# A change to a kernel

A Trainium2 kernel in raw Bass. Each change is traced through the code before it is run; then its result is given, and at the end why.

## The inputs

From the reference program:

~~~python
D_MODEL = 1024
BATCH = 1
SEQ = 512
DEPTH = 1
DEC_BATCH = 1
DEC_SEQ = 64
PAST_LEN = 256
CHUNK = 64
GLA_HEADS = 4
GLA_DK = 64
GLA_DV = 128
GLA_LOWRANK = 16
GLA_TAU = 16.0
GLA_BLOCK = 16
ATT_HEADS = 8
ATT_KV_HEADS = 2
ATT_HD = 64
IDX_HEADS = 4
IDX_DIM = 64
TOPK_MAX = 256
D_FF = 2816
EPS = 1e-6
GLA_QK = GLA_HEADS * GLA_DK
GLA_V = GLA_HEADS * GLA_DV
ATT_Q = ATT_HEADS * ATT_HD
ATT_KV = ATT_KV_HEADS * ATT_HD
MIX_WIDTH = GLA_V + ATT_Q
IN_WIDTH = 2 * GLA_QK + GLA_V + GLA_LOWRANK + GLA_V + ATT_Q + 2 * ATT_KV + IDX_HEADS * IDX_DIM + IDX_DIM + IDX_HEADS
kernel_name = 'hybrid_gla_dsa_macaron_stream_step'
_drawn_inputs = setup_inputs
def setup_inputs(seed: int = 0) -> dict:
    key = jax.random.key(seed)
    ks = iter(jax.random.split(key, 40))
    f32 = jnp.float32
    def nrm(shape, scale):
        return jax.random.normal(next(ks), shape, f32) * scale
    def gain(shape):
        return 1.0 + 0.02 * jax.random.normal(next(ks), shape, f32)
    D = D_MODEL
    return {
        'x_prompt': nrm((BATCH, SEQ, D), 1.0),
        'x_sample': nrm((DEC_BATCH, DEC_SEQ, D), 1.0),
        'c_prompt': nrm((BATCH, D), 1.0),
        'c_sample': nrm((DEC_BATCH, D), 1.0),
        'cache_k': nrm((DEPTH, DEC_BATCH, PAST_LEN, ATT_KV_HEADS, ATT_HD), 1.0),
        'cache_v': nrm((DEPTH, DEC_BATCH, PAST_LEN, ATT_KV_HEADS, ATT_HD), 1.0),
        'cache_idx_k': nrm((DEPTH, DEC_BATCH, PAST_LEN, IDX_DIM), 1.0),
        'state_gla': nrm((DEPTH, DEC_BATCH, GLA_HEADS, GLA_DK, GLA_DV), 0.5),
        'w_ada': nrm((DEPTH, D, 9 * D), 0.5 * D ** -0.5),
        'b_ada': nrm((DEPTH, 9 * D), 0.02),
        'g_ffn1': gain((DEPTH, D)),
        'w1_gate': nrm((DEPTH, D, D_FF), D ** -0.5),
        'w1_up': nrm((DEPTH, D, D_FF), D ** -0.5),
        'w1_down': nrm((DEPTH, D_FF, D), D_FF ** -0.5),
        'g_mix': gain((DEPTH, D)),
        'w_in': nrm((DEPTH, D, IN_WIDTH), D ** -0.5),
        'w_a2': nrm((DEPTH, GLA_LOWRANK, GLA_QK), GLA_LOWRANK ** -0.5),
        'b_a': nrm((DEPTH, GLA_QK), 0.1),
        'g_gla': gain((DEPTH, GLA_DV)),
        'g_q': gain((DEPTH, ATT_HD)),
        'g_k': gain((DEPTH, ATT_HD)),
        'w_out': nrm((DEPTH, MIX_WIDTH, D), MIX_WIDTH ** -0.5),
        'g_ffn2': gain((DEPTH, D)),
        'w2_gate': nrm((DEPTH, D, D_FF), D ** -0.5),
        'w2_up': nrm((DEPTH, D, D_FF), D ** -0.5),
        'w2_down': nrm((DEPTH, D_FF, D), D_FF ** -0.5),
        'g_out': gain((DEPTH, D)),
    }
def setup_inputs(seed=0):
    import zlib
    import numpy as np
    out = dict(_drawn_inputs(seed))
    spreads = {}
    factors = {'cache_k': 23.844,
     'state_gla': 3.783,
     'g_ffn1': 8.0,
     'g_gla': 179.603,
     'g_q': 200.0,
     'g_k': 25.048,
     'g_ffn2': 22.531,
     'g_out': 21.742,
     'cache_v': 8.0,
     'cache_idx_k': 6.005}
    for name, (base, spread) in spreads.items():
        noise = np.random.default_rng([zlib.crc32(name.encode()), seed]).standard_normal(out[name].shape)
        drawn = base * np.exp(spread * noise) if base else spread * noise
        out[name] = __import__('jax').numpy.asarray(drawn.astype(out[name].dtype))
    for name, factor in factors.items():
        out[name] = (out[name] * factor).astype(out[name].dtype)
    return out
~~~

## The kernel

This version passes the check below. Parts that the changes do not touch are left out, as marked.

~~~python
from contextlib import ExitStack
import numpy as np
import concourse.bass as bass
from concourse import mybir
ALU = mybir.AluOpType
ACT = mybir.ActivationFunctionType
F32 = mybir.dt.float32
F32R = mybir.dt.float32r
I32 = mybir.dt.int32
P = 128
D = 1024
KD = D // P
DFF = 2816
NF = DFF // P
NPROMPT = 512
NSAMPLE = 64
T = NPROMPT + NSAMPLE
HALF = T // 2
PAST = 256
LSAMPLE = PAST + NSAMPLE
CREDIT = 2
LAG = 4
SPARE = 2
GLA_HEADS, GLA_DK, GLA_DV, LOWRANK, GBLOCK = 4, 64, 128, 16, 16
# ... lines 25 to 35 left out
NZ = 22
# ... lines 37 to 45 left out
NCONST = sum(w for _, w in CONST_AT.values())
def program(nc, I, O):
    with ExitStack() as ctx:
        at = [-(-nc.sbuf_base // 64) * 64]
        def place(name, shape, dt=F32, offset=None):
            size = 4 * int(np.prod(shape[1:]))
            if offset is None:
                offset = at[0]
                at[0] += -(-size // 32) * 32
            return nc.alloc_sbuf_tensor_at(name, list(shape), dt, offset=offset)
        x = place("x", [P, KD, T])
        mod = place("mod", [P, 9 * KD, 2])
# ... lines 58 to 62 left out
        ones = place("ones", [P, P])
        sumsq = place("sumsq", [P, T])
        rstd = place("rstd", [P, T])
        tmp_a = place("tmp_a", [P, 2, T])
        tmp_b = place("tmp_b", [P, 2, T])
        cond_at = at[0]
        cond_all = place("cond_all", [P, 2, D])
# ... lines 70 to 73 left out
        ada = place("ada", [P, 2, D])
        h_at = at[0]
        h_hi = place("h_hi", [P, KD, T], F32R)
        h_lo = place("h_lo", [P, KD, T], F32R)
        g_at = at[0]
        g_hi = place("g_hi", [P, NF, T], F32R)
        g_lo = place("g_lo", [P, NF, T], F32R)
# ... lines 81 to 90 stand in the diff
        at[0] = g_at
        z = place("z", [P, NZ, T])
        const = place("const", [P, NCONST])
        score = place("score", [P, 4, 512])
# ... lines 95 to 100 left out
        w_a2 = place("w_a2", [LOWRANK, 2 * P])
# ... lines 102 to 110 left out
        after = at[0]
# ... lines 112 to 127 left out
        def c(name, rows=P):
            a, w = CONST_AT[name]
            return const[0:rows, a:a + w]
# ... lines 131 to 137 left out
        acc = ctx.enter_context(nc.psum_tensor("acc", [P, 4, 512], F32))
        aux = ctx.enter_context(nc.psum_tensor("aux", [P, 4, 512], F32))
        def sem(name):
            return ctx.enter_context(nc.semaphore(name))
        def accumulator(b):
            return acc[:, 2 * b:2 * b + 2, 0:HALF]
        def wide(b):
            return aux[:, 2 * b:2 * b + 2, 0:HALF]
        unused_products = aux[:, 2:4, :]
        scaled_x = tmp_a[:, 0, :], tmp_a[:, 1, :], sumsq[:, :]
# ... lines 148 to 156 stand in the diff
        cond_ready, cond_all_ready, start_sum, ada_step, ada_kept = (
            sem(n) for n in ("cond_ready", "cond_all_ready", "start_sum", "ada_step", "ada_kept"))
        mod_ready, shift_ready = sem("mod_ready"), sem("shift_ready")
        consts_ready, sq_ready, sumsq_ready, ss_ready, rms_ready, rstd_ready, scaled, shifted, h_ready = (
            sem(n) for n in ("consts_ready", "sq_ready", "sumsq_ready", "ss_ready", "rms_ready", "rstd_ready",
                             "scaled", "shifted", "h_ready"))
        silu_ready, g_full, g_rounded, g_ready, x_part, x_added, square_made = (
            sem(n) for n in ("silu_ready", "g_full", "g_rounded", "g_ready", "x_part", "x_added", "square_made"))
        z_ready, mix_rounded, mix_ready = sem("z_ready"), sem("mix_rounded"), sem("mix_ready")
        iw_made, iw_ready, logit_made, relu_ready, logit_used = (
            sem(n) for n in ("iw_made", "iw_ready", "logit_made", "relu_ready", "logit_used"))
        top_found, top_taken, tick = sem("top_found"), sem("top_taken"), sem("tick")
        za_made, log_ready, decay_ready, exp_ready, gla_in_ready = (
            sem(n) for n in ("za_made", "log_ready", "decay_ready", "exp_ready", "gla_in_ready"))
        qk_sq, qk_ss, qk_rms, qk_rstd, qk_wide, qk_ready = (
            sem(n) for n in ("qk_sq", "qk_ss", "qk_rms", "qk_rstd", "qk_wide", "qk_ready"))
        v_turned, v_ready = sem("v_turned"), sem("v_ready")
        tok_made, tok_ready, block_ready, attn_made, attn_ready, u_made, s_ready, inter_made, o_ready, s_first = (
            sem(n) for n in ("tok_made", "tok_ready", "block_ready", "attn_made", "attn_ready", "u_made",
                             "s_ready", "inter_made", "o_ready", "s_first"))
        o_within, attn_zero, q_zero, q_apart = sem("o_within"), sem("attn_zero"), sem("q_zero"), sem("q_apart")
        gla_sq, gla_ss, gla_ss_kept, gla_rms, gla_rstd, gla_wide = (
            sem(n) for n in ("gla_sq", "gla_ss", "gla_ss_kept", "gla_rms", "gla_rstd", "gla_wide"))
        s_made, s_biased, p_exp, p_ready, pT_made, pT_ready, pv_made, att_ready = (
            sem(n) for n in ("s_made", "s_biased", "p_exp", "p_ready", "pT_made", "pT_ready", "pv_made",
                             "att_ready"))
        y_ready, y_gained, y_pool_ready = sem("y_ready"), sem("y_gained"), sem("y_pool_ready")
        Y_POOL, Y_VECTOR = (1, 3, 6), (0, 2, 4, 5, 7)
        stored, y_stored = sem("stored"), sem("y_stored")
        act_step, vec_step = sem("act_step"), sem("vec_step")
        FFN1, DOWN1, Z0, WOUT, FFN2, DOWN2 = np.cumsum([0, 2 * NF, 4 * KD, NZ, KD, 2 * NF]).tolist()
# ... lines 188 to 200 left out
        def _(sp):
            def load(u, slot, source, nk=KD):
                sp.wait_ge(split, u + 1)
                sp.dma_start(raw[:, slot, 0:nk, :], source.rearrange("p (k n) -> p k n", k=nk)).then_inc(raw_in[slot], 16)
# ... lines 205 to 211 stand in the diff
                    load(f * 2 + first, 0, w_gate[f])
                    load(f * 2 + (first + 1), 1, w_up[f])
                    if n == 1:
                        load_pair(f)
# ... lines 216 to 218 left out
                with sp.Fori(0, KD // 4) as i:
                    for j in range(2):
                        load_down(i, j)
                        if n == 1:
                            load_pair(i * 2 + (NF + j))
                with sp.Fori(KD // 4, KD // 2) as i:
# ... lines 225 to 250 stand in the diff
                for j in range(2):
                    load(i * 2 + (Z0 + j), j, I["w_in"][i * 2 + j])
                load_pair(i + (NF + KD // 2))
            sp.wait_ge(used, Z0 + CREDIT)
            for dst, name in ((const[:, :], "const"), (small[:, 0:6], "small"), (w_a2[:, :], "w_a2"),
                              (kT_sample[:, 0:PAST], "cache_kT"), (ikT_sample[:, 0:PAST], "cache_ikT"),
                              (v_sample[:, 0:2, :], "cache_v"), (state_in[:, :, :], "state")):
                sp.dma_start(dst, I[name]).then_inc(mixer_in, 16)
            with sp.Fori(2, NZ // 2) as i:
                for j in range(2):
                    load(i * 2 + (Z0 + j), j, I["w_in"][i * 2 + j])
            for j in range(2):
                load(WOUT + j, j, I["w_out"][j])
            sp.wait_ge(v_ready, 2)
            sp.dma_start(O["ikT"], z[0:HD, IK, :]).then_inc(stored, 16)
            sp.dma_start(O["vT"], z[:, AV, :]).then_inc(stored, 16)
            sp.wait_ge(qk_ready, 5)
            sp.dma_start(O["kT"], z[:, AK, :]).then_inc(stored, 16)
            sp.wait_ge(s_ready, NPROMPT // GBLOCK)
            sp.dma_start(O["state_prompt"], state[:, :, (NPROMPT // GBLOCK) % 9, :]).then_inc(stored, 16)
            sp.wait_ge(s_ready, STEPS)
            sp.dma_start(O["state_sample"], state[:, :, (STEPS + 1) % 9, :]).then_inc(stored, 16)
# ... lines 273 to 276 left out
            for k in range(KD):
                if k in Y_POOL:
                    sp.wait_ge(y_pool_ready, Y_POOL.index(k) + 1)
                else:
                    sp.wait_ge(y_ready, Y_VECTOR.index(k) + 1)
                sp.dma_start(O["yT"][:, k, :], y[:, k, :]).then_inc(y_stored, 16)
            sp.wait_ge(y_stored, 16 * KD)
            sp.wait_ge(stored, 16 * 5)
        @block.gpsimd
        def _(pool):
            pool.sem_inc(split, CREDIT)
            pool.memset(ones[:, :], 1.0).then_inc(consts_ready, 1)
# ... lines 289 to 314 left out
            pool.wait_ge(z_ready, NZ + SPARE)
            pool.wait_ge(split, WOUT + 2 + CREDIT)
# ... lines 317 to 319 left out
            for i, (t0, nt, _, _) in enumerate(TILES):
                for half in range(nt // (4 * GBLOCK)):
                    blocks = slice(4 * half, 4 * half + 4)
                    pool.wait_ge(tok_ready, i + 1)
                    if i:
                        pool.wait_ge(u_made, 8 * i - 4 + 4 * half)
                    pool.tensor_tensor(
# ... lines 327 to 329 left out
                        ALU.mult).then_inc(block_ready, 1)
# ... lines 331 to 341 left out
            for n, k in enumerate(Y_POOL):
                pool.wait_ge(y_gained, n + 1)
                pool.tensor_tensor(y[:, k, :], y[:, k, :], rstd[:, :], ALU.mult).then_inc(y_pool_ready, 1)
        @block.scalar
        def _(act):
            steps = [0]
            for s in (z_ready, silu_ready):
                act.sem_inc(s, SPARE)
            def settle(ins):
                steps[0] += 1
                ins.then_inc(act_step, 1)
                act.wait_ge(act_step, steps[0])
            def round_unit(n, u, slot, nk=KD):
                act.wait_ge(raw_in[slot], n)
                act.wait_ge(used, u + 1)
                act.activation(w_hi[:, slot, 0:nk, :], raw[:, slot, 0:nk, :], ACT.Copy).then_inc(rounded, 1)
            def round_next(u, slot, nk=KD):
                round_unit(16 * (u // 2 + 1), u, slot, nk)
            def rms(n):
                for half in range(2):
                    act.wait_ge(ss_ready, 2 * n + half + 1)
                    act.activation(rstd[:, HALF * half:HALF * (half + 1)], aux[:, half, 0:HALF], ACT.Sqrt, bias=eps,
                                   scale=1.0 / D).then_inc(rms_ready, 1)
            def norm(n, shift_at):
                act.preload_act_table(ACT.Sqrt)
                rms(n)
                if n:
# ... lines 369 to 375 stand in the diff
                    act.wait_ge(scaled, KD * n + k + 1)
                    for s, cols in enumerate((slice(0, NPROMPT), slice(NPROMPT, T))):
                        ins = act.activation(h_hi[:, k, cols], scaled_x[k % 3][:, cols], ACT.Identity,
                                             bias=mod[:, shift_at + k, s:s + 1])
                    ins.then_inc(shifted, 1)
            def ffn(n, first, down_first, next_size):
                done = NF * (n - 1)
                def silu(f):
                    act.wait_ge(used, f * 2 + (first + 1 + CREDIT))
                    act.wait_ge(g_full, f + (done + SPARE))
                    act.activation(halves(tmp_a[:, 0, :]), accumulator(0), ACT.Silu).then_inc(silu_ready, 1)
                act.preload_act_table(ACT.Silu)
# ... lines 388 to 397 left out
                    for q in range(8):
                        round_unit(i * 64 + (8 * down_first + 16 * (q // 2) + 32), i * 8 + (down_first + 2 + q), q % 2,
                                   DOWN_PARTS[q % 2][1])
                for q in range(6):
# ... lines 402 to 417 stand in the diff
                for j in range(2):
                    round_unit(i * 16 + (8 * Z0 + 32), i * 2 + (Z0 + 2 + j), j)
                    act.wait_ge(used, i * 2 + (Z0 + j + 1 + CREDIT))
                    act.activation(halves(z[:, bass.ds(i * 2 + j, 1), :].rearrange("p o n -> p (o n)")), accumulator(j),
# ... lines 422 to 425 left out
            act.activation(iw[:, 0:3, :], aux[:, 0, 0:96].rearrange("p (i n) -> p i n", i=3), ACT.Copy,
                           scale=(IDX_HEADS * HD) ** -0.5)
            act.activation(iw[0:NSAMPLE, 3, :], aux[0:NSAMPLE, 0, 96:128], ACT.Copy,
                           scale=(IDX_HEADS * HD) ** -0.5).then_inc(iw_ready, 1)
            for m in range(4 * IDX_HEADS):
# ... lines 431 to 434 left out
                act.activation(tmp_a[0:nq, m % 2, 0:nk], aux[0:nq, 1 + m % 3, 0:nk], ACT.Relu).then_inc(relu_ready, 1)
# ... lines 436 to 457 left out
            act.activation(v_prompt[:, :, :], aux[:, 0, :].rearrange("p (i n) -> p i n", i=4), ACT.Copy).then_inc(v_ready, 1)
            act.activation(v_sample[0:NSAMPLE, 2, :], aux[0:NSAMPLE, 1, 0:P], ACT.Copy).then_inc(v_ready, 1)
# ... lines 460 to 468 left out
            def turned_tile(i):
# ... lines 470 to 476 left out
                act.activation(k_tok[0:nt, :], acc[0:nt, 1, 0:2 * P], ACT.Copy).then_inc(tok_ready, 1)
# ... lines 478 to 484 left out
            def gla_step(n):
# ... lines 486 to 492 left out
                if (b == 6 and i) or n == STEPS + 3:
# ... lines 494 to 496 left out
                    act.activation(rstd[0:4, t0:t0 + nt], acc[0:4, 1, 2 * P:2 * P + nt], ACT.Copy).then_inc(gla_ss_kept, 1)
            def turned(m):
# ... lines 499 to 507 left out
                act.activation(probs_t[:, 0:full, r, 0:nq], src[:, 0:full, 0:nq], ACT.Copy).then_inc(pT_ready, 1)
            def gathered(g):
# ... lines 510 to 513 left out
                act.activation(z[rows, AQ:AQ + 4, t0:t0 + nq],
                               aux[rows, 2, :].rearrange("p (r q) -> p r q", r=4)[:, :, 0:nq], ACT.Copy).then_inc(att_ready, 1)
            turned_tile(0)
            act.preload_act_table(ACT.Exp)
            for r in range(2):
                rows = slice(GLA_DK * r, GLA_DK * (r + 1))
                act.activation(q_half[rows, :, r, :], z[rows, GQ:GQ + 2, :], ACT.Copy).then_inc(q_apart, 1)
            for m in range(SLOTS + 1):
# ... lines 522 to 536 left out
                if m == SLOTS:
                    for k in range(GLA_HEADS):
                        act.wait_ge(gla_in_ready, 2 + 2 * (k + 1))
                        act.activation(h_hi[:, k, :], z[:, GV + k, :], ACT.Copy).then_inc(mix_rounded, 1)
            act.wait_ge(att_ready, len(TILES) * KV_HEADS)
            for k in range(4, KD):
                act.activation(h_hi[:, k, :], z[:, AQ + k - 4, :], ACT.Copy).then_inc(mix_rounded, 1)
# ... lines 544 to 550 left out
            for k in Y_POOL:
                act.activation(y[:, k, :], x[:, k, :], ACT.Copy, scale=gains[:, 3, k:k + 1]).then_inc(y_gained, 1)
        @block.tensor
        def _(pe):
            pe.sem_inc(used, CREDIT)
            def product(u, slot, b, operand_hi, operand_lo, ks, first=True, last=True):
                pe.wait_ge(split, u + (1 + CREDIT))
                for n, k in enumerate(ks):
                    for m, (w, a) in enumerate(((w_hi, operand_hi), (w_hi, operand_lo), (w_lo, operand_hi))):
                        for half in range(2):
                            ins = pe.matmul(acc[:, 2 * b + half, 0:HALF], w[:, slot, n, :],
                                            a[:, k, HALF * half:HALF * (half + 1)],
                                            start=first and n == 0 and m == 0, stop=last and n == len(ks) - 1 and m == 2)
                ins.then_inc(used, 1)
            def product_pair(u, arrived, before):
                pe.wait_ge(split, u + 2 + CREDIT)
                for step in range(KD + LAG):
                    for b, k in ((0, step), (1, step - LAG)):
# ... lines 569 to 571 left out
                            pe.wait_ge(arrived, before + k + 1)
                        for m, (w, a) in enumerate(((w_hi, h_hi), (w_hi, h_lo), (w_lo, h_hi))):
                            for half in range(2):
                                ins = pe.matmul(acc[:, 2 * b + half, 0:HALF], w[:, b, k, :], a[:, k, HALF * half:HALF * (half + 1)],
                                                start=k == 0 and m == 0, stop=k == KD - 1 and m == 2)
# ... lines 577 to 588 stand in the diff
                done = NF * (n - 1)
                def hidden(f):
                    pe.wait_ge(silu_ready, f + (done + SPARE))
                    product(f * 2 + first, 0, 0, h_hi, h_lo, range(KD))
                    pe.wait_ge(g_full, f + (done + SPARE))
                    product(f * 2 + (first + 1), 1, 1, h_hi, h_lo, range(KD))
                pe.wait_ge(silu_ready, done + SPARE)
                pe.wait_ge(g_full, done + SPARE)
# ... lines 597 to 601 left out
                for j in range(2):
                    pe.wait_ge(g_full if j else silu_ready, NF * n + SPARE)
                    for q, (k0, nk) in enumerate(DOWN_PARTS):
                        if j == 0:
                            pe.wait_ge(g_ready, NF * (n - 1) + k0 + nk + SPARE)
                        product(down_first + 4 * j + q, q % 2, j, g_hi, g_lo, range(k0, k0 + nk), q == 0, q == 3)
                with pe.Fori(1, KD // 2) as i:
                    for j in range(2):
                        pe.wait_ge(x_added, i * 2 + (2 * KD * (n - 1) + j - 1 + SPARE))
                        for q, (k0, nk) in enumerate(DOWN_PARTS):
                            product(i * 8 + (down_first + 4 * j + q), q % 2, j, g_hi, g_lo, range(k0, k0 + nk),
# ... lines 613 to 637 stand in the diff
                    pe.wait_ge(z_ready, i * 2 + (j - 1 + SPARE))
                    product(i * 2 + (Z0 + j), j, j, h_hi, h_lo, range(KD))
            pe.wait_ge(x_added, KD + SPARE)
            product_pair(Z0, h_ready, KD)
            z_pair(1)
            pe.wait_ge(z_ready, 4 + SPARE)
            pe.wait_ge(mixer_in, MIXER_LOADS)
            pe.wait_ge(ada_kept, BESIDE + SPARE)
            for n, (t0, nq, _, _) in enumerate(TILES[1:]):
                ins = pe.transpose(aux[0:nq, 0, 32 * n:32 * n + 32], z[0:32, GA, t0:t0 + nq], ident[0:32, 0:32])
            ins.then_inc(iw_made, 1)
            for m in range(4 * IDX_HEADS):
                t0, nq, nk, _ = TILES[1 + m // IDX_HEADS]
                h = m % IDX_HEADS
                rows = slice(HD * (h % 2), HD * (h % 2) + HD)
# ... lines 653 to 667 left out
            pe.wait_ge(z_ready, AV + 1 + SPARE)
# ... lines 669 to 671 left out
            pe.transpose(aux[0:NSAMPLE, 1, 0:P], z[:, AV, NPROMPT:T], ident).then_inc(v_turned, 1)
# ... lines 673 to 813 left out
            pe.wait_ge(z_ready, NZ + SPARE)
# ... lines 815 to 817 left out
            def head_scores(m):
# ... lines 819 to 824 left out
                pe.matmul(aux[0:nq, 0, 0:nk], z[rows, AQ + r, t0:t0 + nq], keys, start=True, stop=True).then_inc(s_made, 1)
# ... lines 826 to 846 left out
            with pe.Fori(1, KD // 2) as i:
                for j in range(2):
                    pe.wait_ge(x_added, i * 2 + (KD + j - 1 + SPARE))
# ... lines 850 to 853 left out
        def _(vec):
            steps = [0]
            for s in (x_added, g_full, g_ready, ada_step, ada_kept, top_taken, sumsq_ready):
                vec.sem_inc(s, SPARE)
            def mark(ins):
                steps[0] += 1
                ins.then_inc(vec_step, 1)
                return steps[0]
            def settle(ins):
                vec.wait_ge(vec_step, mark(ins))
            def modulate(n, scale_at, gate_at):
                wide = gains[:, n, :].rearrange("p (k o) -> p k o", o=1).to_broadcast([P, KD, 2])
                settle(vec.tensor_scalar(scale[:, :, :], mod[:, scale_at:scale_at + KD, :], 1.0, None, ALU.add))
                vec.tensor_tensor(scale[:, :, :], scale[:, :, :], wide, ALU.mult).then_inc(mod_ready, 1)
            def out_gate(gate_at, factor):
                settle(vec.tensor_scalar(gate[:, :, :], mod[:, gate_at:gate_at + KD, :], factor, None, ALU.mult))
            def norm_rstd(n):
                for half in range(2):
                    vec.wait_ge(rms_ready, 2 * n + half + 1)
                    part = rstd[:, HALF * half:HALF * (half + 1)]
                    vec.reciprocal(part, part).then_inc(rstd_ready, 1)
# ... lines 875 to 895 left out
            def pair(p):
                vec.wait_ge(ada_kept, p + SPARE)
                for j in range(2):
                    vec.wait_ge(ada_in[j], p * 16 + 16)
                    for s in range(2):
                        vec.wait_ge(ada_step, p * 4 + (2 * j + s + SPARE))
                        vec.tensor_tensor_reduce(unused_products, halves(ada[:, j, :]), halves(cond_all[:, s, :]), 1.0, 0.0,
                                                 ALU.mult, ALU.add, ada_part[:, 2 * j + s:2 * j + s + 1]).then_inc(ada_step, 1)
                vec.wait_ge(ada_step, p * 4 + (4 + SPARE))
                units = mod[:, bass.ds(p * 2 + 2 * KD, 2), :].rearrange("p u s -> p (u s)")
                vec.tensor_tensor(units, units, ada_part, ALU.add).then_inc(ada_kept, 1)
            def add_out(d, b, count, made, squared, last_chunk=False):
                vec.wait_ge(used, made)
                a = accumulator(b)
                for lo, hi, s, last in ((0, HALF, 0, 0), (HALF, NPROMPT, 0, 0), (NPROMPT, T, 1, 1)):
                    part = a[:, lo // HALF, lo % HALF:lo % HALF + hi - lo]
                    xs = x[:, bass.ds(d, 1), lo:hi].rearrange("p o n -> p (o n)")
                    gs = gate[:, bass.ds(d, 1), s:s + 1].rearrange("p o n -> p (o n)")
                    ins = vec.scalar_tensor_tensor(xs, part, gs, xs, ALU.mult, ALU.add)
                    if last:
                        ins.then_inc(x_added, 1)
                    else:
                        ins.then_inc(x_part, 1)
                vec.wait_ge(x_added, count + (1 + SPARE))
                vec.wait_ge(x_part, count * 2 + 2)
                if last_chunk:
                    for half in range(2):
                        xs = x[:, d, HALF * half:HALF * (half + 1)]
                        vec.tensor_tensor(tmp_b[:, b, HALF * half:HALF * (half + 1)], xs, xs, ALU.mult).then_inc(last_square, 1)
# ... lines 925 to 931 stand in the diff
                settle(vec.memset(sumsq[:, :], 0.0))
            def ffn(n, added):
                down_first = DOWN1 if n == 1 else DOWN2
                done = NF * (n - 1)
                def hidden(f):
                    if n == 1:
                        pair(f)
                    vec.wait_ge(silu_ready, f + (done + 1) + SPARE)
                    vec.wait_ge(used, f * 2 + ((FFN1 if n == 1 else FFN2) + 2 + CREDIT))
                    vec.wait_ge(g_ready, f + done + SPARE)
                    vec.tensor_tensor(halves(tmp_a[:, 1, :]), halves(tmp_a[:, 0, :]), accumulator(1), ALU.mult).then_inc(g_full, 1)
                    vec.wait_ge(g_full, f + (done + 1) + SPARE)
# ... lines 944 to 948 left out
                with vec.Fori(0, NF // 2) as i:
                    for s in range(2):
                        hidden(i * 2 + s)
                if n == 1:
# ... lines 953 to 959 stand in the diff
                with vec.Fori(0, KD // 4) as i:
                    for j in range(2):
                        if n == 1:
                            pair(i * 2 + (NF + j))
                        added_chunk(i, j)
# ... lines 965 to 986 stand in the diff
                vec.wait_ge(shift_ready, n + 1)
                for k in (2 * n, 2 * n + 1):
# ... lines 989 to 1006 stand in the diff
            norm_rstd(1)
            norm(1, 3 * KD)
            with vec.Fori(0, 2) as i:
                pair(i + (NF + KD // 2))
            vec.wait_ge(mixer_in, MIXER_LOADS)
            vec.wait_ge(z_ready, 4 + SPARE)
            mark(vec.tensor_copy(ikT_sample[:, PAST:LSAMPLE], z[:, IK, NPROMPT:T]))
            vec.wait_ge(vec_step, steps[0])
            vec.wait_ge(iw_ready, 1)
            for m in range(4 * IDX_HEADS):
# ... lines 1017 to 1019 left out
                weight = iw[0:nq, n, LOWRANK + h:LOWRANK + h + 1]
                if h == 0:
                    ins = vec.tensor_scalar(score[0:nq, n, 0:nk], tmp_a[0:nq, m % 2, 0:nk], weight, None, ALU.mult)
# ... lines 1023 to 1034 left out
            def top_rounds(start, stop, tiles, before):
                each = len(tiles)
                with vec.Fori(start, stop) as i:
                    for q, n in enumerate(tiles):
                        _, nq, nk, _ = TILES[1 + n]
                        vec.wait_ge(top_taken, i * each + (before - start * each + q) + SPARE)
# ... lines 1041 to 1062 left out
            vec.wait_ge(z_ready, AQ + 4 + SPARE)
            tiles = [AK, AQ, AQ + 1, AQ + 2, AQ + 3]
            for j, n in enumerate(tiles):
                if j == 4:
                    vec.wait_ge(qk_ss, 1)
                vec.tensor_tensor((tmp_a if j % 4 < 2 else tmp_b)[:, j % 2, :], z[:, n, :], z[:, n, :], ALU.mult).then_inc(qk_sq, 1)
# ... lines 1069 to 1074 left out
            for j, n in enumerate(tiles):
# ... lines 1076 to 1078 left out
                vec.scalar_tensor_tensor(halves(z[:, n, :]), halves(z[:, n, :]), gain_k if j == 0 else gain_q8,
                                         wide(j % 2), ALU.mult, ALU.mult).then_inc(qk_ready, 1)
# ... lines 1081 to 1083 left out
            vec.wait_ge(z_ready, GV + SPARE)
            for j in range(2):
# ... lines 1086 to 1088 left out
                vec.tensor_tensor(z[:, GK + j, :], z[:, GK + j, :], exp_end[:, j, :], ALU.mult).then_inc(gla_in_ready, 1)
# ... lines 1090 to 1093 left out
            vec.wait_ge(top_taken, 4 * rounds_s + 3 * (rounds_p - rounds_s) + SPARE)
# ... lines 1095 to 1130 left out
            def tile_squares(i):
                t0, nt, _, _ = TILES[i]
                vec.wait_ge(o_ready, i + 1)
                vec.tensor_tensor(q_half[:, :, :, t0:t0 + nt].rearrange("p j r n -> p (j r) n"), z[:, GV:GV + 4, t0:t0 + nt],
                                  z[:, GV:GV + 4, t0:t0 + nt], ALU.mult).then_inc(gla_sq, 1)
            def gla_finish(h):
                vec.wait_ge(gla_wide, h + 1)
                vec.wait_ge(z_ready, NZ + SPARE)
                vec.scalar_tensor_tensor(halves(z[:, GV + h, :]), halves(z[:, GV + h, :]), gain_gla,
                                         accumulator(h % 2), ALU.mult, ALU.mult).then_inc(gla_in_ready, 1)
                vec.wait_ge(gla_in_ready, 2 + 2 * h + 1)
                vec.tensor_tensor(z[:, GV + h, :], z[:, GV + h, :], z[:, GR + h, :], ALU.mult).then_inc(gla_in_ready, 1)
            def scaled_probs(m):
# ... lines 1144 to 1147 left out
                vec.tensor_scalar(tmp_a[0:nq, m % 2, 0:nk], tmp_a[0:nq, m % 2, 0:nk], stats[0:nq, m % 2, 3:4], None,
                                  ALU.mult).then_inc(p_ready, 1)
# ... lines 1150 to 1162 left out
            for m in range(SLOTS + 1):
                if m:
                    scaled_probs(m - 1)
                if m < SLOTS:
# ... lines 1167 to 1171 left out
                    settle(vec.tensor_tensor_reduce(tmp_a[0:nq, m % 2, 0:nk], aux[0:nq, 0, 0:nk], tmp_b[0:nq, m % 2, 0:nk],
                                                    1.0, TAKEN, ALU.add, ALU.max, stats[0:nq, m % 2, 0:1]))
                    vec.tensor_scalar(stats[0:nq, m % 2, 1:2], stats[0:nq, m % 2, 0:1], -1.0, None, ALU.mult).then_inc(s_biased, 1)
# ... lines 1175 to 1178 left out
                if m == NORM_SLOT + 1:
                    vec.wait_ge(gla_rms, 1)
                    settle(vec.reciprocal(rstd[0:4, :], rstd[0:4, :]))
# ... lines 1182 to 1185 left out
            for k in range(KD):
                source = z[:, GV + k, :] if k < 4 else z[:, AQ + k - 4, :]
                vec.wait_ge(mix_rounded, k + 1)
                vec.tensor_tensor(h_lo[:, k, :], source, h_hi[:, k, :].bitcast(F32), ALU.subtract).then_inc(mix_ready, 1)
# ... lines 1190 to 1196 stand in the diff
                    mixed_chunk(i, j)
            for j in range(2):
                mixed_chunk(KD // 2 - 1, j, j == 1)
            modulate(2, 7 * KD, None)
            norm_rstd(2)
# ... lines 1202 to 1204 left out
            norm_rstd(3)
            vec.wait_ge(rstd_ready, 8)
            for k in Y_VECTOR:
                vec.scalar_tensor_tensor(y[:, k, :], x[:, k, :], gains[:, 3, k:k + 1], rstd[:, :], ALU.mult, ALU.mult).then_inc(y_ready, 1)
def constants():
    p = np.arange(P)
    out = np.zeros((P, NCONST), np.float32)
    def put(name, value, rows=P):
        a, w = CONST_AT[name]
        out[0:rows, a:a + w] = np.asarray(value, np.float32).reshape(rows, w)
    put("ident", np.eye(P))
    put("causal", (p[:, None] // GBLOCK == p[None, :] // GBLOCK) & (p[:, None] <= p[None, :]))
    put("block", p[:, None] // GBLOCK == np.arange(8)[None, :])
    put("carry", np.tile(np.arange(T) % GBLOCK != 0, (P, 1)))
    put("dist", np.abs(np.arange(512)[None, :] - 384 - p[:, None]))
    row = np.arange(10)
    tile = np.arange(5)
# ... lines 1222 to 1224 left out
    head = np.arange(4)
    own = np.broadcast_to(head[None, :, None] == head[None, None, :], (P, 4, 4))
    put("gla_sum", own)
    put("gla_spread", own.transpose(2, 1, 0), 4)
# ... lines 1229 to 1235 stand in the diff
}
OUTPUTS = {"yT": (P, KD, T), "kT": (P, T), "vT": (P, T), "ikT": (HD, T), "state_prompt": (P, 2, GLA_DV),
           "state_sample": (P, 2, GLA_DV)}
def laid_out(v):
    v = {n: np.asarray(a) for n, a in v.items()}
    def units(w):
        k, n = w.shape
        return w.reshape(k // P, P, n // P, P).transpose(2, 1, 0, 3).reshape(n // P, P, k)
    def by_partition(a):
        return a.reshape(-1, P).T
    out = {}
    x = np.concatenate([v["x_prompt"][0], v["x_sample"][0]])
    out["x"] = x.T.reshape(KD, P, T).transpose(1, 0, 2)
    c = np.stack([v["c_prompt"][0], v["c_sample"][0]])
    out["cond"] = c.T.reshape(KD, P, 2).transpose(1, 0, 2)
    out["cond_row"] = c.reshape(1, 2 * D)
    out["b_ada"] = np.repeat(by_partition(v["b_ada"][0])[:, :, None], 2, axis=2)
    out["gains"] = np.stack([by_partition(v[n][0]) for n in ("g_ffn1", "g_mix", "g_ffn2", "g_out")], axis=1)
    b_a = by_partition(v["b_a"][0])
# ... lines 1255 to 1262 stand in the diff
    padding = np.zeros((D, P - LOWRANK - IDX_HEADS), np.float32)
    out["w_in"] = units(np.concatenate([iq, ik, ik, ga, iw, padding, ak, av, paired, gq, gk, gv, gr], axis=1))
    out["w_a2"] = v["w_a2"][0]
    w_out = v["w_out"][0]
    att = w_out[512:].reshape(KV_HEADS, PER_KV, HD, D).transpose(1, 0, 2, 3).reshape(512, D)
    out["w_out"] = units(np.concatenate([w_out[:512], att]))
    for n in ("w1_gate", "w1_up", "w1_down", "w2_gate", "w2_up", "w2_down"):
        out[n] = units(v[n][0])
    out["cache_kT"] = v["cache_k"][0, 0].reshape(PAST, P).T
    ik_past = v["cache_idx_k"][0, 0].T
    out["cache_ikT"] = np.concatenate([ik_past, ik_past])
    out["cache_v"] = v["cache_v"][0, 0].reshape(2, P, P).transpose(1, 0, 2)
    out["state"] = v["state_gla"][0, 0].reshape(2, P, GLA_DV).transpose(1, 0, 2)
    return {n: np.ascontiguousarray(out[n]) for n in INPUTS}
def kernel(**inputs):
# ... lines 1278 to 1281 left out
    made = {n: nc.dram_tensor(f"{n}_out", shape, F32, kind="ExternalOutput").ap() for n, shape in OUTPUTS.items()}
# ... lines 1283 to 1292 left out
~~~

## The check

Each version is built for the chip and then run in the instruction-level simulator with its race detector on. The run must end, and the outputs must be finite and agree with the reference within bounds. A version can fail by a data race, a semaphore race, a deadlock, NaN or inf, wrong values, a read of memory that it has not written, or a refusal by the build. The simulator fills memory that was never written with NaN and refuses most reads of bytes that still belong to an earlier tile.

## Change 1, to the kernel above

~~~diff
--- before.py
+++ after.py
@@ -81,10 +81,9 @@
         end = at[0]
         assert end <= nc.sbuf_usable_end
         at[0] = g_at
-        ada_units = place("ada_units", [P, KD, KD, P])
-        ada_rows = place("ada_rows", [P, KD, D])
-        start_dump = place("start_dump", [P, 2, D])
-        start_part = place("start_part", [P, KD, 2])
+        ada_units = place("ada_units", [P, KD // 2, KD, 4 * P])
+        start_row = place("start_row", [P, 2, 4 * P])
+        start_ident = place("start_ident", [2, 2])
         cond = place("cond", [P, KD, 2])
         scond = place("scond", [P, KD, 2])
         assert at[0] <= end
@@ -148,9 +147,9 @@
         def halves(ap):
             return ap.rearrange("p (a n) -> p a n", a=2)
         small_in, x_in, mixer_in = sem("small_in"), sem("x_in"), sem("mixer_in")
-        units_in = [sem(f"units_in{n}") for n in range(KD // 2)]
-        rows_in = [sem(f"rows_in{n}") for n in range(KD // 2)]
-        cond_in, start_step, sq_used, last_square = (sem(n) for n in ("cond_in", "start_step", "sq_used", "last_square"))
+        units_in = [sem(f"units_in{n}") for n in range(KD)]
+        cond_in, cond_row_in, row_made, row_kept, last_square = (
+            sem(n) for n in ("cond_in", "cond_row_in", "row_made", "row_kept", "last_square"))
         raw_in = [sem(f"raw_in{n}") for n in range(2)]
         ada_in = [sem(f"ada_in{n}") for n in range(2)]
         rounded, split, used = sem("rounded"), sem("split"), sem("used")
@@ -205,7 +204,7 @@
             def load_pair(p):
                 for j in range(2):
                     sp.wait_ge(ada_step, p * 4 + (2 * j - 2 + SPARE))
-                    sp.dma_start(ada[:, j, :], I["w_ada_rows"][p * 2 + (KD + j)]).then_inc(ada_in[j], 16)
+                    sp.dma_start(ada[:, j, :], I["w_ada_rows"][p * 2 + j]).then_inc(ada_in[j], 16)
             def load_ffn(n, first, down_first):
                 w_gate, w_up, w_down = I[f"w{n}_gate"], I[f"w{n}_up"], I[f"w{n}_down"]
                 with sp.Fori(1 if n == 1 else 0, NF) as f:
@@ -225,26 +224,21 @@
                     for j in range(2):
                         load_down(i, j)
             sp.dma_start(cond[:, :, :], I["cond"]).then_inc(cond_in, 16)
-            sp.dma_start(cond_all[:, :, :].rearrange("p s k -> p (s k)"), I["cond_row"].to_broadcast([P, 2 * D])).then_inc(cond_in, 16)
-            def load_rows(n):
-                sp.dma_start(ada_rows[:, 2 * n:2 * n + 2, :], I["w_ada_rows"][2 * n:2 * n + 2].rearrange("m p k -> p m k")
-                             ).then_inc(rows_in[n], 16)
             def load_units(n):
-                sp.dma_start(ada_units[:, 2 * n:2 * n + 2, :, :],
-                             I["w_ada_units"][:, 2 * n:2 * n + 2, :].rearrange("p m (k n) -> p m k n", k=KD)
-                             ).then_inc(units_in[n], 16)
-            load_rows(0)
+                for half in range(2):
+                    ks = slice(KD // 2 * half, KD // 2 * (half + 1))
+                    sp.dma_start(ada_units[:, n, ks, :], I["w_ada_units"][n][:, ks, :]).then_inc(units_in[2 * n + half], 16)
+            sp.dma_start(start_ident[:, :], I["const"][0:2, 0:2]).then_inc(small_in, 16)
             sp.dma_start(x[:, :, :], I["x"]).then_inc(x_in, 16)
             load_units(0)
             sp.dma_start(mod[:, :, :], I["b_ada"]).then_inc(small_in, 16)
             sp.dma_start(gains[:, :, :], I["gains"]).then_inc(small_in, 16)
             for n in (1, 2):
-                load_rows(n)
                 load_units(n)
             load(FFN1, 0, I["w1_gate"][0])
             load(FFN1 + 1, 1, I["w1_up"][0])
-            load_rows(3)
             load_units(3)
+            sp.dma_start(cond_all[:, :, :].rearrange("p s k -> p (s k)"), I["cond_row"].to_broadcast([P, 2 * D])).then_inc(cond_row_in, 16)
             load_pair(0)
             load_ffn(1, FFN1, DOWN1)
             with sp.Fori(0, 2) as i:
@@ -369,7 +363,9 @@
                     act.wait_ge(mod_ready, n)
                 for k in range(KD):
                     if n == 0 and k % 2 == 0:
-                        if k == 6:
+                        act.wait_ge(row_made, k // 2 + 1)
+                        act.activation(start_row[0:2, k // 2 % 2, :], aux[0:2, 2 + k // 2 % 2, :], ACT.Copy).then_inc(row_kept, 1)
+                        if k == 4:
                             for s in range(2):
                                 round_next(s, s)
                         act.wait_ge(shift_ready, k // 2 + 1)
@@ -402,16 +398,22 @@
                     round_next(down_first + 4 * KD - 6 + q, q % 2, DOWN_PARTS[q % 2][1])
                 for s in range(2 if next_size else 0):
                     round_next(down_first + 4 * KD + s, s, next_size)
-            act.wait_ge(cond_in, 32)
+            act.wait_ge(cond_in, 16)
             act.activation(scond[:, :, :], cond[:, :, :], ACT.Silu).then_inc(cond_ready, 1)
-            act.activation(cond_all[:, :, :], cond_all[:, :, :], ACT.Silu).then_inc(cond_all_ready, 1)
             act.wait_ge(consts_ready, 2)
             for k in range(KD):
                 act.wait_ge(x_in, 16)
                 if k >= 2:
-                    act.wait_ge(sq_used, k - 1)
-                act.activation(tmp_b[:, k % 2, :], x[:, k, :], ACT.Square).then_inc(sq_ready, 1)
+                    act.wait_ge(sumsq_ready, k - 1 + SPARE)
+                if k < KD - 1:
+                    act.activation(tmp_b[:, k % 2, :], x[:, k, :], ACT.Square).then_inc(sq_ready, 1)
+                else:
+                    for half in range(2):
+                        cols = slice(HALF * half, HALF * (half + 1))
+                        act.activation(tmp_b[:, 1, cols], x[:, k, cols], ACT.Square).then_inc(last_square, 1)
             norm(0, 0)
+            act.wait_ge(cond_row_in, 16)
+            act.activation(cond_all[:, :, :], cond_all[:, :, :], ACT.Silu).then_inc(cond_all_ready, 1)
             ffn(1, FFN1, DOWN1, KD)
             norm(1, 3 * KD)
             def z_pair(i, function=ACT.Copy):
@@ -577,12 +579,12 @@
                         if k == KD - 1:
                             ins.then_inc(used, 1)
             def mean_square(n):
-                pe.wait_ge(sumsq_ready, (KD - 1) * n + SPARE)
+                pe.wait_ge(sumsq_ready, (KD - 1) * (n + 1) + SPARE)
                 for half in range(2):
                     pe.matmul(aux[:, half, 0:HALF], ones[:, :], sumsq[:, HALF * half:HALF * (half + 1)],
                               start=True, stop=False)
                 for half in range(2):
-                    pe.wait_ge(last_square, 2 * n - 1 + half)
+                    pe.wait_ge(last_square, 2 * n + 1 + half)
                     pe.matmul(aux[:, half, 0:HALF], ones[:, :], tmp_b[:, 1, HALF * half:HALF * (half + 1)],
                               start=False, stop=True).then_inc(ss_ready, 1)
             def ffn(n, first, down_first):
@@ -613,25 +615,30 @@
                                     q == 0, q == 3)
                 mean_square(2 * n - 1)
             pe.wait_ge(consts_ready, 2)
-            for k in range(KD):
-                pe.wait_ge(sq_ready, k + 1)
-                for half in range(2):
-                    ins = pe.matmul(aux[:, half, 0:HALF], ones[:, :], tmp_b[:, k % 2, HALF * half:HALF * (half + 1)],
-                                    start=(k == 0), stop=(k == KD - 1))
-                    if k == KD - 1:
-                        ins.then_inc(ss_ready, 1)
-                if k < KD - 1:
-                    ins.then_inc(sq_used, 1)
+            def start_columns(n):
+                pe.wait_ge(row_kept, n + 1)
+                pe.wait_ge(small_in, 48)
+                pe.wait_ge(rms_ready, 2)
+                if n >= 2:
+                    pe.wait_ge(shift_ready, n - 1)
+                for u in range(4):
+                    ins = pe.transpose(aux[:, n % 2, 2 * u:2 * u + 2], start_row[0:2, n % 2, P * u:P * u + P], start_ident[:, :])
+                ins.then_inc(start_sum, 1)
             pe.wait_ge(cond_ready, 1)
             for n in range(KD // 2):
-                pe.wait_ge(units_in[n], 16)
                 if n >= 2:
-                    pe.wait_ge(shift_ready, n - 1)
-                for u in range(2):
-                    for k in range(KD):
-                        ins = pe.matmul(aux[:, 2 + n % 2, 2 * u:2 * u + 2], ada_units[:, 2 * n + u, k, :], scond[:, k, :],
-                                        start=(k == 0), stop=(k == KD - 1))
-                ins.then_inc(start_sum, 1)
+                    pe.wait_ge(row_kept, n - 1)
+                for k in range(KD):
+                    if k % (KD // 2) == 0:
+                        pe.wait_ge(units_in[2 * n + k // (KD // 2)], 16)
+                    ins = pe.matmul(aux[0:2, 2 + n % 2, :], scond[:, k, :], ada_units[:, n, k, :],
+                                    start=(k == 0), stop=(k == KD - 1))
+                ins.then_inc(row_made, 1)
+                if n == 0:
+                    mean_square(0)
+                else:
+                    start_columns(n - 1)
+            start_columns(KD // 2 - 1)
             ffn(1, FFN1, DOWN1)
             def z_pair(i):
                 for j in range(2):
@@ -925,7 +932,7 @@
                     return
                 xs = x[:, bass.ds(d, 1), :].rearrange("p o n -> p (o n)")
                 vec.tensor_tensor(tmp_b[:, b, :], xs, xs, ALU.mult).then_inc(square_made, 1)
-                vec.wait_ge(square_made, squared + 1)
+                vec.wait_ge(square_made, squared - (KD - 1) + 1)
                 vec.wait_ge(sumsq_ready, squared + SPARE)
                 vec.tensor_tensor(sumsq[:, :], sumsq[:, :], tmp_b[:, b, :], ALU.add).then_inc(sumsq_ready, 1)
             def zero_sumsq():
@@ -953,7 +960,7 @@
                     vec.wait_ge(ada_kept, NF + SPARE)
                 out_gate(2 * KD if n == 1 else 8 * KD, 0.5)
                 zero_sumsq()
-                squared = 0 if n == 1 else 2 * (KD - 1)
+                squared = KD - 1 if n == 1 else 3 * (KD - 1)
                 def added_chunk(i, j, last=False):
                     add_out(i * 2 + j, j, i * 2 + (added + j), i * 8 + (down_first + 4 * j + 4 + CREDIT),
                             i * 2 + (squared + j), last)
@@ -965,22 +972,14 @@
                 for i in range(KD // 4, KD // 2):
                     for j in range(2):
                         added_chunk(i, j, i == KD // 2 - 1 and j == 1)
-            def start_unit(u):
-                vec.wait_ge(rows_in[u // 2], 16)
-                for s in range(2):
-                    if u:
-                        vec.wait_ge(start_step, 2 * u + s - 1)
-                    vec.tensor_tensor_reduce(start_dump[:, s, :], ada_rows[:, u, :], cond_all[:, s, :],
-                                             1.0, 0.0, ALU.mult, ALU.add, start_part[:, u, s:s + 1]).then_inc(start_step, 1)
             def start_mod(n):
                 units = slice(2 * n, 2 * n + 2)
                 scales = slice(KD + 2 * n, KD + 2 * n + 2)
-                vec.wait_ge(start_step, 4 * n + 4)
-                vec.wait_ge(small_in, 32)
-                added = mark(vec.tensor_tensor(mod[:, scales, :], mod[:, scales, :], start_part[:, units, :], ALU.add))
                 vec.wait_ge(start_sum, n + 1)
+                added = mark(vec.tensor_tensor(mod[:, scales, :], mod[:, scales, :],
+                                               aux[:, n % 2, 0:4].rearrange("p (u s) -> p u s", s=2), ALU.add))
                 vec.tensor_tensor(mod[:, units, :], mod[:, units, :],
-                                  aux[:, 2 + n % 2, 0:4].rearrange("p (u s) -> p u s", s=2), ALU.add).then_inc(shift_ready, 1)
+                                  aux[:, n % 2, 4:8].rearrange("p (u s) -> p u s", s=2), ALU.add).then_inc(shift_ready, 1)
                 vec.wait_ge(vec_step, added)
                 wide = gains[:, 0, units].rearrange("p (k o) -> p k o", o=1).to_broadcast([P, 2, 2])
                 settle(vec.scalar_tensor_tensor(scale[:, units, :], mod[:, scales, :], 1.0, wide, ALU.add, ALU.mult))
@@ -989,18 +988,17 @@
                     scaled_tile(0, k)
                 for k in (2 * n, 2 * n + 1):
                     low_tile(0, k, 0)
+            settle(vec.memset(sumsq[:, :], 0.0))
+            for k in range(KD - 1):
+                vec.wait_ge(sq_ready, k + 1)
+                if k:
+                    vec.wait_ge(sumsq_ready, k + SPARE)
+                vec.tensor_tensor(sumsq[:, :], sumsq[:, :], tmp_b[:, k % 2, :], ALU.add).then_inc(sumsq_ready, 1)
+            norm_rstd(0)
+            vec.wait_ge(small_in, 48)
+            for n in range(KD // 2):
+                start_mod(n)
             vec.wait_ge(cond_all_ready, 1)
-            for u in range(4):
-                start_unit(u)
-            norm_rstd(0)
-            start_mod(0)
-            for u in range(4, 6):
-                start_unit(u)
-            start_mod(1)
-            start_mod(2)
-            for u in range(6, 8):
-                start_unit(u)
-            start_mod(3)
             ffn(1, 0)
             vec.wait_ge(ada_kept, NF + KD // 2 + SPARE)
             modulate(1, 4 * KD, None)
@@ -1190,7 +1188,7 @@
             out_gate(5 * KD, 1.0)
             zero_sumsq()
             def mixed_chunk(i, j, last=False):
-                add_out(i * 2 + j, j, i * 2 + (KD + j), i * 2 + (WOUT + j + 1 + CREDIT), i * 2 + (KD - 1 + j),
+                add_out(i * 2 + j, j, i * 2 + (KD + j), i * 2 + (WOUT + j + 1 + CREDIT), i * 2 + (2 * (KD - 1) + j),
                         last)
             with vec.Fori(0, KD // 2 - 1) as i:
                 for j in range(2):
@@ -1229,7 +1227,7 @@
     return out
 INPUTS = {
     "x": (P, KD, T), "cond": (P, KD, 2), "cond_row": (1, 2 * D), "b_ada": (P, 9 * KD, 2), "gains": (P, 4, KD), "small": (P, 6), "const": (P, NCONST),
-    "w_ada_units": (P, KD, D), "w_ada_rows": (8 * KD, P, D), "w_in": (NZ, P, D), "w_a2": (LOWRANK, 2 * P),
+    "w_ada_units": (KD // 2, P, KD, 4 * P), "w_ada_rows": (7 * KD, P, D), "w_in": (NZ, P, D), "w_a2": (LOWRANK, 2 * P),
     "w_out": (KD, P, D), "w1_gate": (NF, P, D), "w1_up": (NF, P, D), "w1_down": (KD, P, DFF),
     "w2_gate": (NF, P, D), "w2_up": (NF, P, D), "w2_down": (KD, P, DFF),
     "cache_kT": (P, PAST), "cache_ikT": (P, PAST), "cache_v": (P, 2, P), "state": (P, 2, GLA_DV),
@@ -1255,8 +1253,9 @@
     out["small"] = np.stack([np.tile(v["g_q"][0], 2), np.tile(v["g_k"][0], 2), v["g_gla"][0],
                              np.zeros(P, np.float32), b_a[:, 0], b_a[:, 1]], axis=1)
     out["const"] = constants()
-    out["w_ada_units"] = units(v["w_ada"][0][:, :KD * P]).transpose(1, 0, 2)
-    out["w_ada_rows"] = v["w_ada"][0].T.reshape(9 * KD, P, D)[KD:]
+    shift, sc = (v["w_ada"][0][:, D * n:D * n + D].reshape(KD, P, KD // 2, 2 * P) for n in range(2))
+    out["w_ada_units"] = np.concatenate([sc, shift], axis=3).transpose(2, 1, 0, 3)
+    out["w_ada_rows"] = v["w_ada"][0].T.reshape(9 * KD, P, D)[2 * KD:]
     sizes = (256, 256, 512, LOWRANK, 512, 512, 128, 128, 256, 64, 4)
     gq, gk, gv, ga, gr, aq, ak, av, iq, ik, iw = np.split(v["w_in"][0], np.cumsum(sizes)[:-1], axis=1)
     paired = aq.reshape(D, KV_HEADS, PER_KV, HD).transpose(0, 2, 1, 3).reshape(D, HEADS * HD)
~~~

### Trace

1. Diff, in order.
 - SBUF at `g_at`: `ada_rows`, `start_dump` and `start_part` go; `ada_units` becomes [P,4,8,512]; `start_row` [P,2,512] and `start_ident` [2,2] are new.
 - Semaphores: `units_in` has 8 members; `rows_in`, `start_step` and `sq_used` go; `cond_row_in`, `row_made` and `row_kept` are new.
 - SP: `load_pair` row index; `load_units` in halves; identity load on `small_in`; `cond_all` loaded late.
 - ScalarE: copies of rows from aux banks 2/3; rounding at k=4; squares gated by `sumsq_ready`; last square in halves; Silu of `cond_all` after `norm(0)`.
 - TensorE: `mean_square(0)`, row products, `start_columns` into aux banks 0/1.
 - VectorE: sum of squares, `start_mod` reads PSUM, shifted `squared` bases.
 - Host: `w_ada_units`, `w_ada_rows` layouts.

2. Space. `ada_units` takes 4·8·512·4 = 65536 B, `start_row` 4096, the identity 32, `cond` and `scond` 64 each: about 69.8 KB. The `g_hi`/`g_lo` pair spans 2·22·576·4 = 202752 B. `assert at[0] <= end` holds. The h tiles lie below `g_at`, so `norm(0)` writing `h_hi` does not touch `ada_units`. `g_hi` is written only after FFN products, which TensorE issues after its last start transpose and which complete in program order.

3. Squares. ScalarE at k=2 waits `sumsq_ready` 3, that is SPARE 2 plus the add of k=0, which read slot 0. At k=7 it waits 8: adds 0..5 are done and slot 1 was last read by add 5. VectorE settles the memset, and add k waits `sumsq_ready, k + SPARE`, so each add sees the previous one. After k=6 the value is 9. `mean_square(0)` waits 7+2 = 9, then `last_square` 1 and 2, both from ScalarE's halves. The two `ss_ready` increments match `rms(0)`.

4. Do later counts still fit? FFN1: `squared` starts at 7, first wait `sumsq_ready` 9 (met), `square_made` 7-7+1 = 1. Its last add (i=3, j=0) brings the value to 16, and `mean_square(1)` waits 14+2 = 16 with `last_square` 3, 4. Mix: base 14, `square_made` 8 after seven earlier; it ends at 23. FFN2: base 21, `square_made` 15, end 30 = 28+2, `last_square` 7, 8 for n=3. All agree. The call for the mix norm is left out.

5. `sumsq` is also `scaled_x[2]`. Can `scaled_tile` overwrite it while TensorE reads? VectorE passes `norm_rstd(0)` only after `rms_ready` 2, which follows `ss_ready` 2, after every ones-matmul. The same chain frees `tmp_b`.

6. Deadlock walk. TensorE order: row0, mean_square, row1, columns0, row2, columns1, row3, columns2, columns3.
 - ScalarE k=0 needs `row_made` 1, gives `row_kept` 1, then waits `shift_ready` 1. Columns0 needs `row_kept` 1 and `rms_ready` 2, both given; `start_mod(0)` gives `shift_ready` 1.
 - k=2: `row_made` 2 was issued before columns0; `row_kept` 2 releases columns1 and row3.
 - k=4: `row_made` 3 came before columns1; columns2 needs `row_kept` 3 and `shift_ready` 1.
 - k=6: row3 precedes columns2; columns3 needs `row_kept` 4 and `shift_ready` 2.
 No ring. SP queues all units before any wait beyond `split` 1 and 2, met by Pool's CREDIT of 2. Rounding at k=4 waits `raw_in` 16, loaded before `load_units(3)`, and `used` 1 and 2, met by CREDIT.

7. Reuse of `start_row`. Slot 0 is rewritten at k=4; ScalarE has already waited `shift_ready` 1 at k=0, which implies `start_sum` 1, so transposes 0 have read it. Slot 1 at k=6 is covered by `shift_ready` 2. RAW goes through `row_kept`.

8. PSUM banks, where the Trainium skill's PSUM page makes any two engines in one bank and quadrant collide.
 - Bank 2: row0 written, ScalarE reads after `row_made` 1, row2 waits `row_kept` 1. Bank 3: row3 waits `row_kept` 2.
 - Bank 0: ScalarE's Sqrt read ends before `rms_ready` 2, which columns0 waits. VectorE reads after `start_sum` 1. Columns2 waits `shift_ready` 1. The first of the two VectorE reads carries only `vec_step`; does `shift_ready` cover it? It sits on the later instruction of a strict FIFO engine whose next op starts after the previous pipeline empties, and the first read precedes it. Bank 1 likewise with `shift_ready` 2.
 - `pair(0)` writes banks 2/3 by `unused_products` after VectorE has waited `start_sum` 4, which follows `row_kept` 4.
 - - `mean_square(1)` rewrites banks 0/1 long after `h_ready` 8, produced in `start_mod(3)` after its PSUM reads.

9. Operand rules. The row product has stationary [128,2] and moving [128,512] fp32, output [2,512], exactly one bank. The transpose takes [2,128] with a [2,2] identity to [128,2]. Four transposes in one bank use disjoint columns and nothing accumulates there. Each VectorE add has one PSUM input. Row groups complete before mean_square starts in other banks.

10. Values. `shift, sc` are columns 0..1023 and 1024..2047; each reshapes to (k, p, n, 256), and [sc, shift] is transposed to (n, p, k, 512), matching `INPUTS`. Transposes u=0,1 carry scale into columns 0:4, u=2,3 shift into 4:8, read as `(u s)`; `mod` scales sit at KD+2n. `w_ada_rows` drops 16 unit blocks, leaving 56 = 7·8, and the pairs (22+4+2 = 28) start at `mod` unit 2·KD, so `p * 2 + j` fits.

11. Loads. `small_in` has three DMAs, and both printed waits are 48, the whole total, so no partial count is trusted. The `start_ident` load takes `const[0:2, 0:2]`; `CONST_AT` is left out, so that `ident` starts at column 0 is not printed, though `put` lists it first. `cond` is covered by `cond_in` 16; `cond_all` by `cond_row_in` 16, then Silu, then `cond_all_ready` before the first `pair`.

12. Removed waits. `rows_in` and `start_step` guarded only deleted buffers; `sq_used` is replaced by `sumsq_ready`. The old 32 on `small_in` is replaced by 48 before `start_mod`, covering `mod` and `gains`. `start_mod(0)` follows `norm_rstd(0)` as it did; the bodies of `scaled_tile` and `low_tile` are left out.

13. Weighing. No printed line yields a fault. The riskiest new access is TensorE's rewrite of aux banks 0/1 by transposes, closed by `pe.wait_ge(rms_ready, 2)` and `pe.wait_ge(shift_ready, n - 1)`. The remaining doubt is the unseen column of `ident`. The forecast is that the version will pass.

Verdict before the run: it passes the check (chance of passing: 85 in 100).

### Result

The version passed the check. It also gave the right result on a Trainium2 chip.

## Why change 1 passed

A near version failed with a semaphore race:

~~~text
SemaphoreRace: SP (I-123) increments semaphore 111:cond_in from 16 to 32 and is not ordered after Activation (I-946)'s wait for it >= 16, which can be met by SP (I-106) (incremented it to 16) and also by this update: on hardware the wait may pass after either.
~~~

From that version to this one (the hunks that bear on the fault; 2 others are left out):

~~~diff
--- before.py
+++ after.py
@@ -149,5 +149,6 @@
         small_in, x_in, mixer_in = sem("small_in"), sem("x_in"), sem("mixer_in")
         units_in = [sem(f"units_in{n}") for n in range(KD)]
-        cond_in, row_made, row_kept, last_square = (sem(n) for n in ("cond_in", "row_made", "row_kept", "last_square"))
+        cond_in, cond_row_in, row_made, row_kept, last_square = (
+            sem(n) for n in ("cond_in", "cond_row_in", "row_made", "row_kept", "last_square"))
         raw_in = [sem(f"raw_in{n}") for n in range(2)]
         ada_in = [sem(f"ada_in{n}") for n in range(2)]
@@ -238,5 +239,5 @@
             load(FFN1 + 1, 1, I["w1_up"][0])
             load_units(3)
-            sp.dma_start(cond_all[:, :, :].rearrange("p s k -> p (s k)"), I["cond_row"].to_broadcast([P, 2 * D])).then_inc(cond_in, 16)
+            sp.dma_start(cond_all[:, :, :].rearrange("p s k -> p (s k)"), I["cond_row"].to_broadcast([P, 2 * D])).then_inc(cond_row_in, 16)
             load_pair(0)
             load_ffn(1, FFN1, DOWN1)
@@ -412,5 +413,5 @@
                         act.activation(tmp_b[:, 1, cols], x[:, k, cols], ACT.Square).then_inc(last_square, 1)
             norm(0, 0)
-            act.wait_ge(cond_in, 32)
+            act.wait_ge(cond_row_in, 16)
             act.activation(cond_all[:, :, :], cond_all[:, :, :], ACT.Silu).then_inc(cond_all_ready, 1)
             ffn(1, FFN1, DOWN1, KD)
~~~

The easiest place to break was the early wait `act.wait_ge(cond_in, 16)`. The original kernel put both loads, `cond` and `cond_all`, on `cond_in` and waited for the full 32, so no partial count was used. The change lets the Silu of `cond` start at 16 and moves the `cond_all` load late on SP. What keeps this right is `.then_inc(cond_row_in, 16)` with its own `act.wait_ge(cond_row_in, 16)`: `cond_in` now has one DMA, whose full count is 16.

The near version kept the late load on `cond_in` and waited for 32 after `norm(0, 0)`. Its message says I-123 takes `cond_in` from 16 to 32 and is not ordered after the wait of I-946 for 16, which I-106 can also meet. I-106 is likely the `cond` load, I-123 the `cond_all` load and I-946 the wait before the first Silu. SP waits for nothing that follows that Silu before it issues the late load.

The rule comes from the message: a wait must not be one that different unordered increments can meet. The Trainium skill's DMA page gives the chip side: engines of two DMAs in flight on one semaphore can together fill a count before the first has landed. That harm is not run.

The trace in hindsight. The forecast was right. Step 11 decided it, covering `cond` by `cond_in` 16 and `cond_all` by `cond_row_in` 16, though it never says why they must be separate.

Step 2, "202752 B": 2·22·576·4 is 101376; 69792 still fits.

Step 8, "whose next op starts after the previous pipeline empties": the Vector page says an op that is not held starts earlier. Bank 0 is also covered since `row_kept` 3 follows ScalarE's `scaled` wait, after `vec.wait_ge(vec_step, added)`; this rests partly on the left-out `scaled_tile`.

Step 9, "Row groups complete before mean_square starts": nothing there waits on `row_made`; the banks differ, so it is harmless.

Step 11 rested on the left-out `CONST_AT`, step 4 on a left-out call and step 12 on left-out bodies; the result settles the `ident` column.

To carry over. When a change splits one full-count wait over several DMAs into an early wait and a late one, check that each wait's semaphore has no later DMA increment that is ordered neither after that wait nor after the increments it counted.
